# Moving the end-of-tile decay factor of the chunked recurrence from a subtract-then-exp pair onto the Scalar engine's affine exp

A Trainium2 kernel in raw Bass, reviewed for correctness before it was run.

## The reference

~~~python
import jax, jax.numpy as jnp
from jax import lax
import numpy as np
D_MODEL = 1024
BATCH = 1
SEQ = 2048
DEPTH = 1
DEC_BATCH = 8
DEC_SEQ = 4
PAST_LEN = 16384
PAGE_SIZE = 128
N_META = 16
D_MIX = D_MODEL
D_POOL = D_MIX // 2
D_REC = D_MIX - D_POOL
POOL_WINDOWS = (2, 4, 8, 16)
N_POOL_GROUPS = len(POOL_WINDOWS)
POOL_GROUP = D_POOL // N_POOL_GROUPS
POOL_BUF = max(POOL_WINDOWS) - 1
REC_HEAD_F = 128
N_REC_HEADS = D_REC // REC_HEAD_F
REC_HEAD_I = D_REC // N_REC_HEADS
REC_CHUNK = 64
D_FF = 2816
CONV_W = 3
D_IN = D_POOL + 4 * D_REC
EPS = 1e-6
kernel_name = 'hymba_pool_hgrn2_convffn_step'
def rmsnorm(x, g):
    xf = x.astype(jnp.float32)
    y = xf * lax.rsqrt(jnp.mean(xf * xf, axis=-1, keepdims=True) + EPS)
    return (y * g.astype(jnp.float32)).astype(x.dtype)
def pool_mix(u, prev, start, w_pool, scale):
    N, T, _ = u.shape
    uf = u.astype(jnp.float32)
    ext = jnp.concatenate([prev.astype(jnp.float32), uf], axis=1)
    c = jnp.concatenate([jnp.zeros((N, 1, D_POOL), jnp.float32), jnp.cumsum(ext, axis=1)], axis=1)
    pos = start + jnp.arange(T)
    P = POOL_BUF
    outs = []
    for gi, w in enumerate(POOL_WINDOWS):
        cs = c[:, :, gi * POOL_GROUP:(gi + 1) * POOL_GROUP]
        win_sum = cs[:, P + 1:P + 1 + T] - cs[:, P + 1 - w:P + 1 - w + T]
        cnt = jnp.minimum(pos + 1, w).astype(jnp.float32)
        outs.append(win_sum / cnt[None, :, None] - uf[:, :, gi * POOL_GROUP:(gi + 1) * POOL_GROUP])
    m = jnp.stack(outs, axis=2)
    y = jnp.einsum('ntgc,gcd->ntgd', m, w_pool.astype(jnp.float32)).reshape(N, T, D_POOL)
    y = y * scale.astype(jnp.float32)
    return y.astype(u.dtype), ext[:, -POOL_BUF:].astype(prev.dtype)
def gla_chunk(S, q, k, g, v):
    C = q.shape[2]
    G = jnp.cumsum(g, axis=2)
    causal = jnp.tril(jnp.ones((C, C), bool))
    diff = G[:, :, :, None, :] - G[:, :, None, :, :]
    decay = jnp.exp(jnp.where(causal[:, :, None], diff, -jnp.inf))
    A = jnp.einsum('nhtd,nhsd,nhtsd->nhts', q, k, decay)
    o = jnp.einsum('nhts,nhsv->nhtv', A, v) + jnp.einsum('nhtd,nhdv->nhtv', q * jnp.exp(G), S)
    G_last = G[:, :, -1:, :]
    S_new = jnp.exp(G_last[:, :, 0, :])[..., None] * S + jnp.einsum('nhsd,nhsv->nhdv', k * jnp.exp(G_last - G), v)
    return o, S_new
def hgrn2_mix(z, S0, lb, g_norm, lead):
    N, T, _ = z.shape
    zf = z.astype(jnp.float32)
    q, f, i, gate = jnp.split(zf, 4, axis=-1)
    q = jax.nn.silu(q) * REC_HEAD_F ** -0.5
    log_f = jnp.logaddexp(jnp.log(lb), jnp.log1p(-lb) + jax.nn.log_sigmoid(f))
    k = (1.0 - lb) * jax.nn.sigmoid(-f)
    heads = lambda a, d: a.reshape(N, T, N_REC_HEADS, d).transpose(0, 2, 1, 3)
    q, k, log_f = heads(q, REC_HEAD_F), heads(k, REC_HEAD_F), heads(log_f, REC_HEAD_F)
    v = heads(i, REC_HEAD_I)
    S = S0.astype(jnp.float32)
    o, S = gla_chunk(S, q[:, :, :lead], k[:, :, :lead], log_f[:, :, :lead], v[:, :, :lead])
    rest = T - lead
    if rest > 0:
        n_c = rest // REC_CHUNK
        blocks = lambda a: a[:, :, lead:].reshape(N, N_REC_HEADS, n_c, REC_CHUNK, a.shape[-1]).transpose(2, 0, 1, 3, 4)
        def step(S, xs):
            o_c, S = gla_chunk(S, *xs)
            return S, o_c
        S, o_rest = lax.scan(step, S, (blocks(q), blocks(k), blocks(log_f), blocks(v)))
        o_rest = o_rest.transpose(1, 2, 0, 3, 4).reshape(N, N_REC_HEADS, rest, REC_HEAD_I)
        o = jnp.concatenate([o, o_rest], axis=2)
    o = o.transpose(0, 2, 1, 3)
    o = o * lax.rsqrt(jnp.mean(o * o, axis=-1, keepdims=True) + EPS) * g_norm.astype(jnp.float32)
    o = o.reshape(N, T, D_REC) * jax.nn.silu(gate)
    return o.astype(z.dtype), S
def conv_ffn(h, prev, w_a, w_b, conv_w, conv_b, w_down):
    T = h.shape[1]
    a = h @ w_a
    b = h @ w_b
    ext = jnp.concatenate([prev.astype(a.dtype), a], axis=1)
    ac = conv_b + sum(conv_w[j] * ext[:, j:j + T] for j in range(CONV_W))
    y = (jax.nn.gelu(ac, approximate=False) * b) @ w_down
    return y, ext[:, -(CONV_W - 1):].astype(prev.dtype)
def trunk_layer(x, pool_prev, pool_start, S0, conv_prev, lead, n1, w_in, w_pool, pool_scale, lb, g_norm,
                w_out, n2, w_a, w_b, conv_w, conv_b, w_down):
    h = rmsnorm(x, n1)
    z = h @ w_in
    y_pool, pool_new = pool_mix(z[..., :D_POOL], pool_prev, pool_start, w_pool, pool_scale)
    y_rec, S_new = hgrn2_mix(z[..., D_POOL:], S0, lb, g_norm, lead)
    x = x + jnp.concatenate([y_pool, y_rec], axis=-1) @ w_out
    y_ffn, conv_new = conv_ffn(rmsnorm(x, n2), conv_prev, w_a, w_b, conv_w, conv_b, w_down)
    return x + y_ffn, pool_new, S_new, conv_new
def setup_inputs(seed: int = 0) -> dict:
    key = jax.random.key(seed)
    ks = jax.random.split(key, 21)
    nrm = lambda k, shape, s: jax.random.normal(k, shape, jnp.float32) * s
    return {
        'x_prompt': nrm(ks[0], (BATCH, SEQ, D_MODEL), 1.0),
        'x_sample': nrm(ks[1], (DEC_BATCH, DEC_SEQ, D_MODEL), 1.0),
        'state_pool': nrm(ks[2], (DEPTH, DEC_BATCH, POOL_BUF, D_POOL), 1.0),
        'state_rec': nrm(ks[3], (DEPTH, DEC_BATCH, N_REC_HEADS, REC_HEAD_F, REC_HEAD_I), 0.3),
        'state_conv': nrm(ks[4], (DEPTH, DEC_BATCH, CONV_W - 1, D_FF), 1.0),
        'meta_tokens': nrm(ks[5], (N_META, D_MODEL), 1.0),
        'norm1_g': 1.0 + nrm(ks[6], (DEPTH, D_MODEL), 0.02),
        'w_in': nrm(ks[7], (DEPTH, D_MODEL, D_IN), D_MODEL ** -0.5),
        'w_pool': nrm(ks[8], (DEPTH, N_POOL_GROUPS, POOL_GROUP, POOL_GROUP), POOL_GROUP ** -0.5),
        'pool_scale': 1.0 + nrm(ks[9], (DEPTH, D_POOL), 0.02),
        'lb_raw': nrm(ks[10], (DEPTH, D_REC), 0.1),
        'rec_norm_g': 1.0 + nrm(ks[11], (DEPTH, REC_HEAD_I), 0.02),
        'w_out': nrm(ks[12], (DEPTH, D_MIX, D_MODEL), D_MIX ** -0.5),
        'norm2_g': 1.0 + nrm(ks[13], (DEPTH, D_MODEL), 0.02),
        'w_a': nrm(ks[14], (DEPTH, D_MODEL, D_FF), D_MODEL ** -0.5),
        'w_b': nrm(ks[15], (DEPTH, D_MODEL, D_FF), D_MODEL ** -0.5),
        'conv_w': nrm(ks[16], (DEPTH, CONV_W, D_FF), CONV_W ** -0.5),
        'conv_b': nrm(ks[17], (DEPTH, D_FF), 0.01),
        'w_down': nrm(ks[18], (DEPTH, D_FF, D_MODEL), D_FF ** -0.5),
        'final_g': 1.0 + nrm(ks[19], (D_MODEL,), 0.02),
    }
def reference(x_prompt, x_sample, state_pool, state_rec, state_conv, meta_tokens, norm1_g, w_in, w_pool,
              pool_scale, lb_raw, rec_norm_g, w_out, norm2_g, w_a, w_b, conv_w, conv_b, w_down, final_g):
    lb_all = jnp.cumsum(jax.nn.softmax(lb_raw.astype(jnp.float32), axis=0), axis=0)
    lb_all = lb_all - lb_all[:1]
    B = x_prompt.shape[0]
    xp = jnp.concatenate([jnp.broadcast_to(meta_tokens[None].astype(x_prompt.dtype), (B, N_META, D_MODEL)), x_prompt], axis=1)
    xs = x_sample
    pool_p0 = jnp.zeros((B, POOL_BUF, D_POOL), state_pool.dtype)
    rec_p0 = jnp.zeros((B, N_REC_HEADS, REC_HEAD_F, REC_HEAD_I), jnp.float32)
    conv_p0 = jnp.zeros((B, CONV_W - 1, D_FF), state_conv.dtype)
    pool_p, rec_p, conv_p, pool_s, rec_s, conv_s = [], [], [], [], [], []
    for l in range(DEPTH):
        lp = (norm1_g[l], w_in[l], w_pool[l], pool_scale[l], lb_all[l], rec_norm_g[l], w_out[l], norm2_g[l],
              w_a[l], w_b[l], conv_w[l], conv_b[l], w_down[l])
        xp, pp, sp, cp = trunk_layer(xp, pool_p0, 0, rec_p0, conv_p0, N_META, *lp)
        xs, ps, ss, cs = trunk_layer(xs, state_pool[l], PAST_LEN, state_rec[l], state_conv[l], xs.shape[1], *lp)
        pool_p.append(pp); rec_p.append(sp.astype(state_rec.dtype)); conv_p.append(cp)
        pool_s.append(ps); rec_s.append(ss.astype(state_rec.dtype)); conv_s.append(cs)
    y_prompt = rmsnorm(xp, final_g)[:, N_META:]
    y_sample = rmsnorm(xs, final_g)
    return (y_prompt, y_sample, jnp.stack(pool_p), jnp.stack(rec_p), jnp.stack(conv_p),
            jnp.stack(pool_s), jnp.stack(rec_s), jnp.stack(conv_s))
_drawn_inputs = setup_inputs
def setup_inputs(seed=0):
    import zlib
    import numpy as np
    out = dict(_drawn_inputs(seed))
    spreads = {}
    factors = {'meta_tokens': 4.452,
     'pool_scale': 5.268,
     'rec_norm_g': 6.982,
     'norm2_g': 2.751,
     'conv_b': 8.0,
     'final_g': 2.843}
    for name, (base, spread) in spreads.items():
        noise = np.random.default_rng([zlib.crc32(name.encode()), seed]).standard_normal(out[name].shape)
        drawn = base * np.exp(spread * noise) if base else spread * noise
        out[name] = __import__('jax').numpy.asarray(drawn.astype(out[name].dtype))
    for name, factor in factors.items():
        out[name] = (out[name] * factor).astype(out[name].dtype)
    return out
~~~

## The kernel before

This version passed the check below.

Parts that the change does not touch are left out, as marked.

~~~python
from contextlib import ExitStack, contextmanager
import numpy as np
import concourse.bass as bass
from concourse import mybir
F32 = mybir.dt.float32
F32R = mybir.dt.float32r
ALU = mybir.AluOpType
ACT = mybir.ActivationFunctionType
P = 128
D_MODEL = 1024
SEQ = 2048
DEC_BATCH = 8
DEC_SEQ = 4
N_META = 16
D_POOL = 512
POOL_BUF = 15
HEADS = 4
D_FF = 2816
EPS = 1e-6
Q_SCALE = float(P) ** -0.5
WINDOWS = (2, 4, 8, 16)
SAMPLES = DEC_BATCH * DEC_SEQ
HEAD = N_META + SAMPLES
SEQS = 1 + DEC_BATCH
BLOCK = 512
BLOCKS = SEQ // BLOCK
TILES = BLOCK // P
WIDE = HEAD + BLOCK
SIDE = 64
CUT = HEAD + BLOCK // 2
FRONT, BACK = slice(0, CUT), slice(CUT, WIDE)
KD = D_MODEL // P
FT = D_FF // P
UNIT = 1024
UNITS = 96
U_F, U_Q, U_V, U_U, U_GATE, U_OUT, U_UP, U_DOWN = 0, 4, 8, 12, 16, 20, 28, 72
LEVELS = 7
HEAD_LEVELS = 4
EXT = POOL_BUF + N_META
NEXT_AT = 3
TOKEN_BANKS = ((0, 1), (2, 3), (4, 5), (6, 7))
FIRST_TOKEN_BANKS = ((2, 3), (1, 0), (5, 6), (7, 4))
FIRST_HALF_BANKS = (5, 6, 7, 4, 0)
CONV_OUT_BANKS = (3, 6, 7)
U_BEHIND = {0: 1, 2: 2, 4: 3}
POOLED_BEHIND = {0: 0, 1: 1, 3: 2, 10: 3}
GATE_BEHIND = ({5: 0, 7: 1, 8: 2, 10: 3}, {2: 1, 6: 2, 10: 3})
SILU_BEHIND = {10: 0, 11: 1, 12: 2, 13: 3}
PRODUCT_BEHIND = {12 + g: g for g in range(HEADS)}
LOW_BEHIND = ({13: (0,), 14: (1,), 15: (2, 3)}, {12 + g: (g,) for g in range(HEADS)})
CAST = range(4, 14)
AHEAD = [{TILES * (h - 1) - 2 + n: (h, (2 * n, 2 * n + 1)) for h in (2, 3) for n in range(4)}]
AHEAD.append({**AHEAD[0], **{3 * (h - 1) + n: (h, (3 * n, 3 * n + 1, 3 * n + 2)[:3 - n // 2]) for h in (1, 2) for n in range(3)}})
C_IDENT = 0
C_MASK = C_IDENT + P
C_RESET = C_MASK + (1 + LEVELS) * P
C_HMASK = C_RESET + WIDE
C_SEQ = C_HMASK + (1 + HEAD_LEVELS) * HEAD
C_COUNT = C_SEQ + SEQS
C_END = C_COUNT + len(WINDOWS) * N_META
# ... lines 61 to 91 left out
class Order:
    def __init__(self, engine, sem):
        self.engine, self.sem, self.base, self.n = engine, sem, 0, 0
    def mark(self, instruction):
        instruction.then_inc(self.sem, 1)
        self.n += 1
    def settle(self):
        self.engine.wait_ge(self.sem, self.base + self.n)
    @contextmanager
    def loop(self, lo, hi, marks):
# ... lines 102 to 107 left out
def trunk_step(nc, x_prompt, x_sample, state_pool, state_rec, state_conv, meta_tokens, vectors, w_in, w_pool,
               w_out, w_a, w_b, w_down, final_g, tables,
               y_prompt, y_sample, pool_prompt, rec_prompt, conv_prompt, pool_sample, rec_sample, conv_sample):
    with ExitStack() as ctx:
        def sb(name, shape, dt=F32):
            return ctx.enter_context(nc.sbuf_tensor(name, shape, dt))
        def sem(name):
            return ctx.enter_context(nc.semaphore(name))
# ... lines 116 to 118 left out
        with nc.sbuf_tensor("w_raw", [P, 4, 2, UNIT], F32) as w_raw:
# ... lines 120 to 123 left out
        w_split = nc.dram_tensor("w_split", [UNITS, P, 2 * UNIT], F32, kind="Internal").ap()
        with nc.sbuf_tensor("pooled", [P, HEADS, WIDE], F32) as pooled:
# ... lines 126 to 145 left out
        with nc.sbuf_tensor("h_side", [P, KD, 2 * SIDE], F32R) as h_side:
            pass
        arena = sb("arena", [P, 24956])
        ps = ctx.enter_context(nc.psum_tensor("ps", [P, 8, 512], F32))
# ... lines 150 to 243 left out
        pool_in_t, pool_in_taken, u_rows_t, u_rows_ready = (
            sem("pool_in_t"), sem("pool_in_taken"), sem("u_rows_t"), sem("u_rows_ready"))
        dec_ready, dec_exp, kd_ready, eg_ready, qe_ready, lv_ready = (
            sem("dec_ready"), sem("dec_exp"), sem("kd_ready"), sem("eg_ready"), sem("qe_ready"), sem("lv_ready"))
        a_done, a_masked, at_ready, kdt_done, kdt_ready, o_done, su_done, s_ready = (
            sem("a_done"), sem("a_masked"), sem("at_ready"), sem("kdt_done"), sem("kdt_ready"),
# ... lines 250 to 282 left out
        def kd_token(w, hd):
            return kd_tok[:, w, :] if w < 2 else kd_late[1 - hd][:, w - 2, :]
        def win(w):
            return slice(w * P, (w + 1) * P)
        def main(t):
# ... lines 288 to 296 left out
        def up_main(early, r, ab):
            front, back = up_banks(early, r, ab)
            if early:
                return [(ps[:, front, HEAD:CUT], slice(0, BLOCK // 2)), (ps[:, back, HEAD:CUT], slice(BLOCK // 2, BLOCK))]
            return [(ps[:, front:front + 2, HEAD:CUT], slice(0, BLOCK))]
        def like(t, piece):
            return t.rearrange("p (a n) -> p a n", a=2) if len(piece.shape) == 3 else t
        def down_bank(n, t, hd):
            return ((0, 1, 2, 5, 4), (3, 6, 7, 0, 1))[n][t] if hd else 4 * (1 - n) + t
        def next_rows_banks(t, hd):
            return (4, 5) if hd else (4 + 2 * (t % 2), 5 + 2 * (t % 2))
        def u_bank(g):
            return 6 + g % 2 if g else 3
        def y_bank(t, hd):
            return 6 + t % 2 if hd else 1 + 2 * (t % 2)
        def bank(half, tile):
            return (half * (TILES + 1) + tile) % 8
        def exponents(engine, out, g, half, size):
            o = out[:, 0:size].rearrange("p (n t) -> p n t", t=2 * half)
            gg = g[:, 0:size].rearrange("p (n t) -> p n t", t=2 * half)
            bb = gg[:, :, half - 1:half].broadcast_to([P, size // (2 * half), half])
            engine.tensor_tensor(o[:, :, 0:half], bb, gg[:, :, 0:half], ALU.subtract)
            return engine.tensor_tensor(o[:, :, half:2 * half], gg[:, :, half:2 * half], bb, ALU.subtract)
        def exponent(engine, b, h, i):
            g = g_t[:, h, HEAD:WIDE]
            if i == 1:
                if not (first(b) and h == 0):
                    engine.wait_ge(kd_ready, 4 * b + h)
            elif not (first(b) and h == 0 and i == 0):
                engine.wait_ge(lv_ready, LEVELS * (4 * b + h) + max(i - 1, 0))
            if i == LEVELS:
                gw = g.rearrange("p (w t) -> p w t", t=P)
                engine.tensor_tensor(dec[:, i % 2, :].rearrange("p (w t) -> p w t", t=P),
                                gw[:, :, P - 1:P].broadcast_to([P, TILES, P]), gw, ALU.subtract).then_inc(dec_ready, 1)
            else:
                exponents(engine, dec[:, i % 2, :], g, 2 ** i, BLOCK).then_inc(dec_ready, 1)
        @block.sync
        def _(sp):
            def split(u):
                return w_split[u] if isinstance(u, int) else w_split[bass.ds(u, 1)].rearrange("a p n -> (a p) n")
            def keep(slot, u):
                sp.wait_ge(w_ready, u + 1)
                sp.dma_start(split(u), w_both[:, slot].rearrange("p a n -> p (a n)").bitcast(F32)).then_inc(split_stored[slot], 16)
            def unit(b, slot, u, fours, dst, src, kept=None):
                if not (first(b) and isinstance(u, int) and u < 4):
                    sp.wait_ge(unit_done, b * UNITS + u - 3)
                    if first(b):
                        sp.wait_ge(split_stored[slot], 16 * fours)
                    elif isinstance(u, int) and u < 4:
                        sp.wait_ge(split_stored[slot], 16 * (UNITS // 4))
                if not first(b):
                    sp.dma_start(w_both[:, slot].rearrange("p a n -> p (a n)").bitcast(F32),
                                 split(u if kept is None else kept)).then_inc(w_loaded[slot], 16)
                    return
                sp.dma_start(dst, src).then_inc(w_loaded[slot], 16)
                if isinstance(u, int) and u == 3:
                    keep(0, 0)
                if not isinstance(u, int) or u >= 3:
                    keep((slot + 2) % 4, u - 2)
            def raw(slot, k):
                return w_raw[:, slot, 0, :].rearrange("p (k n) -> p k n", k=k)
            w_in_t = w_in.rearrange("(k p) n -> p k n", p=P)
            wout = w_out.rearrange("(k p) n -> p k n", p=P)
            wa = w_a.rearrange("(k p) n -> p k n", p=P)
            wb = w_b.rearrange("(k p) n -> p k n", p=P)
            wdown = w_down.rearrange("(k p) n -> p k n", p=P)
            def body(b):
# ... lines 364 to 390 left out
                for n in range(2):
                    cols = slice(n * 512, (n + 1) * 512)
                    for j in range(2):
# ... lines 394 to 396 left out
                        if (n, j) == (0, 1 if first(b) else 0):
# ... lines 398 to 401 left out
                            for t in () if final(b) else range(TILES):
                                sp.dma_start(x_next[:, t, :],
                                             x_prompt[bass.ds((b + 1) % BLOCKS * BLOCK + P * t, P), :]).then_inc(
                                                 x_next_loaded[t], 16)
                            sp.dma_start(fg, final_g.rearrange("(a d) -> a d", a=1).broadcast_to([P, D_MODEL])
                                         ).then_inc(fg_loaded, 16)
                    for s in range(4):
# ... lines 409 to 441 left out
            for t in range(TILES):
                rows = slice((BLOCKS - 1) * BLOCK + P * t, (BLOCKS - 1) * BLOCK + P * (t + 1))
                sp.wait_ge(front_out, t + 1)
                sp.dma_start(y_prompt[rows, 0:512], x_tok[:, t, 0:512]).then_inc(y_stored[t], 16)
                sp.wait_ge(out_ready, 4 * (BLOCKS - 1) + t + 1)
                sp.dma_start(y_prompt[rows, 512:1024], x_tok[:, t, 512:1024]).then_inc(y_stored[t], 16)
            for t in range(TILES):
                sp.wait_ge(y_stored[t], 16 * (BLOCKS + 1))
            sp.wait_ge(stored, 16 * (1 + HEADS + 2))
        @block.gpsimd
        def _(pool):
            own_high = 0
            def units(j):
                nonlocal own_high
                for s in range(4):
                    if 4 * j + s in CAST:
                        continue
                    pool.wait_ge(w_loaded[s], 16 * (j + 1))
                    if 4 * j + s == CAST[-1] + 1:
                        pool.wait_ge(w_ready, CAST[-1] + 1)
                    nc.gpsimd.tensor_scalar(w_hi[:, s, :], w_raw[:, s, 0, :], 1.0, 1.0, ALU.mult, ALU.mult).then_inc(
                        w_hi_ready, 1)
                    own_high += 1
                    pool.wait_ge(w_hi_ready, own_high)
                    nc.gpsimd.tensor_tensor(w_lo[:, s, :], w_raw[:, s, 0, :], w_hi[:, s, :].bitcast(F32),
                                            ALU.subtract).then_inc(w_ready, 1)
            def ahead(b):
                for h in (1, 2, 3) if first(b) else (2, 3):
                    if h == 1:
                        pool.wait_ge(rec_stored[0], 16 * HEADS // 2)
                    for i in range(1 + LEVELS):
                        exponent(pool, b, h, i)
            for j in range(U_OUT // 4):
                units(j)
            ahead(0)
            for j in range(U_OUT // 4, UNITS // 4):
                units(j)
            with pool.Fori(1, BLOCKS - 1) as b:
                ahead(b)
            ahead(BLOCKS - 1)
        @block.tensor
        def _(pe):
            def three(out, lhs, rhs, first, last):
                nc.tensor.matmul(out, lhs[0], rhs[0], start=first, stop=False)
                nc.tensor.matmul(out, lhs[1], rhs[0], start=False, stop=False)
                return nc.tensor.matmul(out, lhs[0], rhs[1], start=False, stop=last)
            def weights(b, u, s, fours):
                if first(b):
                    pe.wait_ge(w_ready, u + 1)
                else:
                    pe.wait_ge(w_loaded[s], 16 * (UNITS // 4 * b + fours + 1))
            def wslot(s, k):
                return [w[:, s, :].rearrange("p (k n) -> p k n", k=k) for w in (w_hi, w_lo)]
            def features(s, out, cols):
                w = wslot(s, KD)
                for k in range(KD):
                    last = three(out, (w[0][:, k, :], w[1][:, k, :]), (h_hi[:, k, cols], h_lo[:, k, cols]),
                                 k == 0, k == KD - 1)
                return last
            def high_features(s, out, cols):
                w = wslot(s, KD)
# ... lines 503 to 510 left out
            MAIN = slice(HEAD, WIDE)
# ... lines 512 to 673 left out
            def attention(b, hd):
                def scores(i):
# ... lines 676 to 678 left out
                    if w == 0:
                        pe.wait_ge(lv_ready, LEVELS * (4 * b + h + 1))
                    if not (isinstance(n, int) and n < 2):
                        pe.wait_ge(a_masked, n - 1)
# ... lines 683 to 701 left out
                def outputs(i):
# ... lines 703 to 711 left out
                    if not (isinstance(n, int) and n < 1):
                        pe.wait_ge(s_ready, n)
                    nc.tensor.matmul(o, qe[:, h % 2, win(w)], state[:, h, :], start=False, stop=True).then_inc(o_done, 1)
                    if w == 0:
                        pe.wait_ge(kdt_ready, 2 * (4 * b + h + 1))
# ... lines 717 to 1054 left out
        def _(act):
            own = Order(act, act_order)
            def square(x, t, n):
                if not (isinstance(n, int) and n == 0):
                    act.wait_ge(squared, n)
                nc.scalar.activation(junk, x[:, t, :], ACT.Square, accum_out=sumsq[:, t:t + 1]).then_inc(squared, 1)
            def head_square(n):
                act.wait_ge(squared, n)
                nc.scalar.activation(junk[0:HEAD, :], x_tok[0:HEAD, TILES, :], ACT.Square,
                                     accum_out=sumsq[0:HEAD, TILES:TILES + 1]).then_inc(hsquared, 1)
            def root_guess(v, out, ready, value, signal):
                act.wait_ge(ready, value)
                own.mark(nc.scalar.activation(out, v, ACT.Ln))
                own.settle()
                nc.scalar.activation(out, out, ACT.Exp, scale=-0.5).then_inc(signal, 1)
            def rows_hi(n, t, own_buffers=False):
                buf = t32_first[t] if own_buffers else t32
                for half in range(2):
                    act.wait_ge(t32_ready, 2 * (n + t) + half + 1)
                    nc.scalar.copy(h_hi[:, 4 * half:4 * half + 4, main(t)],
                                   buf[:, half, :].rearrange("p (k n) -> p k n", k=4)).then_inc(h_hi_ready, 1)
            def head_hi(w):
                act.wait_ge(ht32_ready, w + 1)
                nc.scalar.copy(h_hi[:, :, 0:HEAD], t32_head.rearrange("p (k n) -> p k n", k=KD)
                               ).then_inc(hh_hi_ready, 1)
            def cast(*units):
                for u in units:
                    act.wait_ge(w_loaded[u % 4], 16 * (u // 4 + 1))
                    nc.scalar.copy(w_hi[:, u % 4, :], w_raw[:, u % 4, 0, :]).then_inc(w_cast, 1)
            def decays(b, h, steps):
                for i in steps:
                    act.wait_ge(dec_ready, 8 * (4 * b + h) + i + 1)
                    nc.scalar.activation(dec[:, i % 2, :], dec[:, i % 2, :], ACT.Exp).then_inc(dec_exp, 1)
                    if i == LEVELS:
                        g = g_t[:, h, HEAD:WIDE]
                        if not (first(b) and h == 0):
                            act.wait_ge(s_ready, 16 * b if h < 2 else 16 * b + 4 * (h - 1))
                        nc.scalar.activation(g_end[:, h, :], g.rearrange("p (w t) -> p w t", t=P)[:, :, P - 1],
                                             ACT.Exp)
                        nc.scalar.activation(qe[:, h % 2, :], g, ACT.Exp).then_inc(eg_ready, 1)
            def head_decays(h):
                act.wait_ge(hdec_ready, h + 1)
                nc.scalar.activation(h_dec[h % 2], h_dec[h % 2], ACT.Exp).then_inc(hdec_exp, 1)
            def head_states(h):
                if h >= 2:
                    act.wait_ge(rec_stored[h % 2], 16 * (h // 2))
                act.dma_start(s0[h % 2], state_rec[:, h].rearrange("n d v -> d n v")).then_inc(rec_state_loaded[h % 2], 16)
            def head_states_out(h):
                act.wait_ge(hs_ready, h + 1)
                act.dma_start(rec_sample[:, h].rearrange("n d v -> d n v"), s0[h % 2]).then_inc(rec_stored[h % 2], 16)
            def head_recurrence(take_u):
                take_u(0)
                for h in range(HEADS):
                    act.wait_ge(hkdt_done, h + 1)
                    if h:
                        act.wait_ge(hs_done, h)
                    nc.scalar.copy(kd_tok[0:HEAD, 0, :], ps[0:HEAD, 5, 0:P]).then_inc(hkdt_ready, 1)
                    if h:
                        head_states_out(h - 1)
                    if h + 1 < HEADS:
                        head_decays(h + 1)
                    if h + 1 < HEADS:
                        head_states(h + 1)
                    act.wait_ge(hof_done, h + 1)
                    nc.scalar.copy(o_feat, ps[:, 4, 0:HEAD]).then_inc(hof_ready, 1)
                    act.wait_ge(ho_done, h + 1)
                    nc.scalar.copy(o_tok[0:HEAD, TILES, win(h)], ps[0:HEAD, 4, 0:P]).then_inc(ho_taken, 1)
                    act.wait_ge(ho_taken, h + 1)
                    if h:
                        act.wait_ge(ho_squared, h)
                    nc.scalar.activation(o_junk[0:HEAD, :], o_tok[0:HEAD, TILES, win(h)], ACT.Square,
                                         accum_out=osumsq[0:HEAD, TILES, h:h + 1]).then_inc(ho_squared, 1)
                    if h + 1 < HEADS:
# ... lines 1128 to 1143 left out
            def last_columns(b, pair):
# ... lines 1145 to 1157 left out
                def front(t):
                    act.wait_ge(last_roots, t // 2 + 1)
                    act.wait_ge(front_ready, t + 1)
                    nc.scalar.activation(x_tok[:, t, 0:512], x_tok[:, t, 0:512], ACT.Copy,
                                         scale=rstd[:, t:t + 1]).then_inc(front_out, 1)
                back_square(0)
                back_square(1)
# ... lines 1165 to 1171 left out
            def body(b, hd):
                lo = 0 if hd else HEAD
                one = tab[:, C_RESET + 1:C_RESET + 2]
                for h in range(HEADS):
                    u, r, l1, l2 = (t[:, h % 2, lo:WIDE] for t in (f_u, f_r, f_one, f_lb))
                    act.wait_ge(f_taken, 4 * b + h + 1)
                    if h >= 2:
                        act.wait_ge(g_ready, 4 * b + h - 1)
                    own.mark(nc.scalar.activation(u, u, ACT.Exp, scale=-1.0))
                    own.settle()
                    own.mark(nc.scalar.activation(l1, u, ACT.Ln, bias=one))
                    nc.scalar.activation(l2, u, ACT.Ln, scale=lb[:, 0, h:h + 1], bias=one).then_inc(f_ln, 1)
                    own.settle()
                    nc.scalar.activation(r, l1, ACT.Exp, scale=-1.0).then_inc(f_exp, 1)
                    if hd:
                        cast(*((4,), (5, 6), (7,), (8, 9))[h])
# ... lines 1188 to 1198 left out
                if hd:
# ... lines 1200 to 1202 left out
                    cast(12)
                    decays(b, 0, range(6, 1 + LEVELS))
                    cast(13)
                else:
                    for h in range(2):
                        decays(b, h, range(1 + LEVELS))
                if hd:
                    act.wait_ge(kd_ready, 1)
# ... lines 1211 to 1243 left out
                def pool_high(g):
                    act.wait_ge(pool_done, 4 * b + g + 1)
                    sc = vec[:, V_SCALE + g:V_SCALE + g + 1]
                    if hd:
                        nc.scalar.activation(h_side[:, g, SIDE:2 * SIDE], ps[:, 6, 0:SIDE], ACT.Copy, scale=sc)
                        nc.scalar.activation(h_hi[:, g, HEAD:CUT], ps[:, 6, HEAD:CUT], ACT.Copy, scale=sc)
                        nc.scalar.activation(h_hi[:, g, BACK], ps[:, 7, HEAD:CUT], ACT.Copy, scale=sc).then_inc(pool_hi, 1)
                    else:
                        nc.scalar.activation(h_hi[:, g, HEAD:WIDE], ps[:, 6 + g % 2, :], ACT.Copy,
                                             scale=sc).then_inc(pool_hi, 1)
                if hd:
                    act.wait_ge(pool_in_taken, 1)
# ... lines 1256 to 1277 left out
                for i in range(HEADS * TILES):
# ... lines 1279 to 1281 left out
                    act.wait_ge(o_done, n + 1)
                    nc.scalar.copy(o_tok[:, w, win(h)], ps[:, 4, 0:P]).then_inc(o_taken, 1)
                    act.wait_ge(o_taken, n + 1)
                    if not (isinstance(n, int) and n == 0):
# ... lines 1286 to 1339 left out
                def up_take(j, r, early, ready, value):
# ... lines 1341 to 1349 left out
                    nc.scalar.copy(a_ext[:, r, 2:2 + BLOCK], ps[:, r, :])
                    nc.scalar.activation(conv[:, r, :], ps[:, r, :], ACT.Identity, bias=bias, scale=w2).then_inc(
                        a_taken, 1)
                def head_take(j, r, early, bias, w2):
                    m = 2 * j + r
                    front = up_banks(early, r, 0)[0]
# ... lines 1356 to 1365 left out
                    own.settle()
                    nc.scalar.activation(hcv, hae[:, :, 2:2 + N_META], ACT.Identity, bias=bias, scale=w2).then_inc(
                        ha_taken, 1)
                    for piece, cols in up_main(early, r, 0):
# ... lines 1370 to 1469 left out
            def scaled(t):
                nc.scalar.activation(xn[:, t % 2, :], x_tok[:, t, :], ACT.Copy, scale=rstd[:, t:t + 1]).then_inc(xn_ready, 1)
            nc.scalar.preload_act_table_set("natural_log_exp_and_others")
            act.wait_ge(sums_cleared, 2)
# ... lines 1474 to 1479 left out
            act.wait_ge(vec_ready, 1)
            nc.scalar.activation(lb[:, 0, :], lb[:, 0, :], ACT.Exp).then_inc(lb_exp, 1)
            act.wait_ge(roots_ready, 1)
            scaled(0)
            scaled(1)
            act.wait_ge(xt_done, 2)
            nc.scalar.activation(xn[0:HEAD, 0, :], x_tok[0:HEAD, TILES, :], ACT.Copy,
                                 scale=rstd[0:HEAD, TILES:TILES + 1]).then_inc(hxn_ready, 1)
            rows_hi(0, 0, True)
            rows_hi(0, 1, True)
# ... lines 1490 to 1513 left out
        def _(dve):
# ... lines 1515 to 1537 left out
            def rows(n, w, x, t, bank0, ahead=True):
# ... lines 1539 to 1549 left out
                for half in range(2):
                    dve.wait_ge(h_hi_ready, 2 * (n + t) + half + 1)
                    v.tensor_tensor(h_lo[:, 4 * half:4 * half + 4, main(t)],
                                    t32[:, half, :].rearrange("p (k n) -> p k n", k=4),
                                    h_hi[:, 4 * half:4 * half + 4, main(t)].bitcast(F32),
                                    ALU.subtract).then_inc(h_ready, 1)
            def first_rows(n, w, t, banks):
                for half in range(2):
# ... lines 1558 to 1562 left out
            def first_low(n, t):
                for half in range(2):
                    dve.wait_ge(h_hi_ready, 2 * (n + t) + half + 1)
                    v.tensor_tensor(h_lo[:, 4 * half:4 * half + 4, main(t)],
                                    t32_first[t][:, half, :].rearrange("p (k n) -> p k n", k=4),
                                    h_hi[:, 4 * half:4 * half + 4, main(t)].bitcast(F32),
                                    ALU.subtract).then_inc(h_ready, 1)
            def head_scaled(w):
                v.tensor_scalar(xn[0:HEAD, w, :], x_tok[0:HEAD, TILES, :], rstd[0:HEAD, TILES:TILES + 1], None,
                                ALU.mult).then_inc(hxn_ready, 1)
            def head_rows(w):
                dve.wait_ge(hxt_done, (1, 3)[w])
                th = t32_head.rearrange("p (k n) -> p k n", k=KD)
                v.tensor_tensor(th, ps[:, w, 0:KD * HEAD].rearrange("p (k n) -> p k n", k=KD),
                                gain[w].unsqueeze(2).broadcast_to([P, KD, HEAD]), ALU.mult).then_inc(ht32_ready, 1)
            def head_low(w):
                th = t32_head.rearrange("p (k n) -> p k n", k=KD)
                dve.wait_ge(hh_hi_ready, (1, 3)[w])
                v.tensor_tensor(h_lo[:, :, 0:HEAD], th, h_hi[:, :, 0:HEAD].bitcast(F32), ALU.subtract).then_inc(hh_ready, 1)
            def gate_bounds():
                dve.wait_ge(lb_exp, 1)
# ... lines 1584 to 1681 left out
            def weight_low(*units):
                for u in units:
# ... lines 1684 to 1686 left out
                    v.tensor_tensor(w_lo[:, u % 4, :], w_raw[:, u % 4, 0, :], w_hi[:, u % 4, :].bitcast(F32),
                                    ALU.subtract).then_inc(w_ready, 1)
            def forget_gates(b, hd):
                lo = 0 if hd else HEAD
# ... lines 1691 to 1699 left out
                def cumulate(h):
# ... lines 1701 to 1706 left out
                    own.settle()
                    v.tensor_tensor_scan(g_t[:, h, c], reset[:, c], low, 0.0, ALU.mult, ALU.add).then_inc(g_ready, 1)
                def keys(h):
                    dve.wait_ge(f_exp, 4 * b + h + 1)
# ... lines 1711 to 1755 left out
            def pool_group(b, hd, g, between=None):
# ... lines 1757 to 1767 left out
                if hd:
# ... lines 1769 to 1778 left out
                    v.tensor_tensor(pooled[:, g, 0:N_META], s[:, 0, POOL_BUF:EXT], hu_ext[:, 0, POOL_BUF:EXT],
                                    ALU.subtract)
                    v.scalar_tensor_tensor(
                        out=pooled[:, g, N_META:HEAD].rearrange("p (n t) -> p n t", t=DEC_SEQ),
                        in0=s[:, 1:SEQS, POOL_BUF:POOL_BUF + DEC_SEQ], scalar=1.0 / w,
                        in1=hu_ext[:, 1:SEQS, POOL_BUF:POOL_BUF + DEC_SEQ], op0=ALU.mult, op1=ALU.subtract)
                if between:
                    between()
# ... lines 1787 to 1791 left out
                v.scalar_tensor_tensor(out=pooled[:, g, HEAD:WIDE], in0=s[:, POOL_BUF:POOL_BUF + BLOCK],
                                       scalar=1.0 / w, in1=ue[:, POOL_BUF:POOL_BUF + BLOCK], op0=ALU.mult,
                                       op1=ALU.subtract).then_inc(pooled_ready, 1)
            def pool_states():
                dve.wait_ge(pool_in_t, 1)
# ... lines 1797 to 1806 left out
            def head_exponents(h):
                g = g_t[:, h, 0:HEAD]
                gs = g[:, N_META:HEAD].rearrange("p (n t) -> p n t", t=DEC_SEQ)
                d = h_dec[h % 2]
                if h >= 2:
                    dve.wait_ge(hs_ready, h - 1)
                v.tensor_tensor(d[:, 0, 0:N_META], g[:, N_META - 1:N_META].broadcast_to([P, N_META]),
                                g[:, 0:N_META], ALU.subtract)
                v.tensor_tensor(d[:, 0, N_META:HEAD].rearrange("p (n t) -> p n t", t=DEC_SEQ),
                                gs[:, :, DEC_SEQ - 1:DEC_SEQ].broadcast_to([P, DEC_BATCH, DEC_SEQ]), gs,
                                ALU.subtract)
                last = v.tensor_copy(d[:, 1, :], g)
                for l in range(HEAD_LEVELS):
                    last = exponents(v, d[:, 2 + l, :], g, 2 ** l, HEAD if 2 ** l < DEC_SEQ else N_META)
                last.then_inc(hdec_ready, 1)
            def head_operands(h):
# ... lines 1823 to 1837 left out
            def head_attention():
                dve.wait_ge(v_taken, 4)
                for h in range(HEADS):
                    if h:
                        dve.wait_ge(hs_done, h)
                    for n0 in range(0, SEQS, 4):
                        m = min(4, SEQS - n0)
                        last = v.tensor_tensor(
                            v_seq[n0 // 4][0:HEAD, :, :],
                            v_tok[0:HEAD, TILES, win(h)].unsqueeze(1).broadcast_to([HEAD, m, P]),
                            tab[0:HEAD, C_SEQ + n0:C_SEQ + n0 + m].unsqueeze(2).broadcast_to([HEAD, m, P]), ALU.mult)
                    last.then_inc(v_seq_ready, 1)
                    dve.wait_ge(ha_done, h + 1)
# ... lines 1851 to 1870 left out
                                                  scalar=h_dec[h % 2][:, 1, c:c + 1],
                                                  in1=ps[:, 1 + i // 4, (i % 4) * P:(i % 4 + 1) * P], op0=ALU.mult,
                                                  op1=ALU.add)
                last.then_inc(hs_ready, 1)
            def level_operand(out, e, k, q, half, size):
                def halves(t):
                    t = t[:, 0:size].rearrange("p (n t) -> p n t", t=2 * half)
                    return t[:, :, 0:half], t[:, :, half:2 * half]
                (ol, orr), (el, er) = halves(out), halves(e)
                v.tensor_tensor(ol, halves(k)[0], el, ALU.mult)
                return v.tensor_tensor(orr, halves(q)[1], er, ALU.mult)
            def operand(b, h, i):
                q, k = q_t[:, h, HEAD:WIDE], k_t[:, h, HEAD:WIDE]
                n = 16 * b + (0 if h < 2 else 4 * (h - 1))
                if i in (0, LEVELS) and not (isinstance(n, int) and n == 0):
                    dve.wait_ge(su_done if i else a_done, n)
                if first(b) and h and i == LEVELS:
                    dve.wait_ge(kdt_done, h)
                dve.wait_ge(dec_exp, 8 * (4 * b + h) + i + 1)
                if i < LEVELS:
                    level_operand(m_lv[h % 2][:, i, :], dec[:, i % 2, :], k, q, 2 ** i, BLOCK).then_inc(lv_ready, 1)
                    return
                v.tensor_tensor(kd_at(h, first(b)), k, dec[:, i % 2, :], ALU.mult).then_inc(kd_ready, 1)
                dve.wait_ge(eg_ready, 4 * b + h + 1)
                v.scalar_tensor_tensor(out=qe[:, h % 2, :], in0=q, scalar=Q_SCALE, in1=qe[:, h % 2, :], op0=ALU.mult,
                                       op1=ALU.mult).then_inc(qe_ready, 1)
            def operands(b, h):
                dve.wait_ge(q_taken, 4 * b + 4)
                exponent(dve, b, h, 0)
                for i in range(1 + LEVELS):
                    if i < LEVELS:
                        exponent(dve, b, h, i + 1)
                    operand(b, h, i)
                    if first(b) and i in (2, 5, LEVELS):
                        weight_low({2: 11, 5: 12, LEVELS: 13}[i])
            def attention(b, hd):
                def masked(i):
                    n = 16 * b + i
                    dve.wait_ge(a_done, n + 1)
                    if not (isinstance(n, int) and n == 0):
                        dve.wait_ge(at_ready, n)
                    v.tensor_tensor(a_all, ps[:, 2 * (i % 2):2 * (i % 2) + 2, :].rearrange("p a b -> p (a b)"), masks,
                                    ALU.mult).then_inc(a_masked, 1)
                    dve.wait_ge(a_masked, n + 1)
                    if hd:
                        if n:
                            dve.wait_ge(o_done, n)
                        v.tensor_tensor(a_sum, a_all[:, 0:4 * P], a_all[:, 4 * P:8 * P], ALU.add).then_inc(at_ready, 1)
                        return
                    own.mark(v.tensor_tensor(a_all[:, 0:4 * P], a_all[:, 0:4 * P], a_all[:, 4 * P:8 * P], ALU.add))
                    own.settle()
                    dve.wait_ge(o_done, n - 1 if i else n)
                    v.tensor_tensor(a_two[:, i % 2, :], a_all[:, 0:2 * P], a_all[:, 2 * P:4 * P], ALU.add).then_inc(
                        at_ready, 1)
                masked(0)
                for i in range(HEADS * TILES):
                    h, w, n = i // TILES, i % TILES, 16 * b + i
                    if i + 1 < HEADS * TILES:
                        masked(i + 1)
                    dve.wait_ge(su_done, n + 1)
                    if not (isinstance(n, int) and n == 0):
# ... lines 1932 to 1942 left out
            def mixer_output(b, hd):
# ... lines 1944 to 1949 left out
                for t in (list(range(TILES)) if not hd else [TILES] + list(range(TILES))):
                    rows = slice(0, P) if t < TILES else slice(0, HEAD)
                    for h in range(HEADS):
                        ot = o_tok[rows, t, win(h)]
                        last = v.tensor_scalar(ot, ot, orstd[rows, 4 * t + h:4 * t + h + 1], None, ALU.mult)
                    if t < TILES:
# ... lines 1956 to 1963 left out
                for t in range(TILES):
# ... lines 1965 to 1967 left out
                    v.tensor_tensor(h_lo[:, 4:8, main(t)], yg[:, t, :].rearrange("p (k n) -> p k n", k=4),
                                    h_hi[:, 4:8, main(t)].bitcast(F32), ALU.subtract).then_inc(y_taken, 1)
                if hd:
                    hy = hyg.rearrange("p (k n) -> p k n", k=4)
# ... lines 1972 to 1976 left out
                    v.tensor_tensor(h_side[:, 4:8, HEAD:SIDE], hy[:, :, 0:rest],
                                    h_side[:, 4:8, SIDE:SIDE + rest].bitcast(F32), ALU.subtract)
                    v.tensor_tensor(h_side[:, 4:8, 0:HEAD], hy, h_side[:, 4:8, SIDE:SIDE + HEAD].bitcast(F32),
                                    ALU.subtract).then_inc(
                        hh_ready, 1)
            def half_residual(b, hd, n, unit, ready, hready):
# ... lines 1983 to 2185 left out
            own.settle()
            v.tensor_tensor(lb[:, 0, :], raw, lb[:, 3, :], ALU.subtract).then_inc(vec_ready, 1)
            first_norm()
            dve.wait_ge(tab_loaded, 16)
# ... lines 2190 to 2193 left out
def kernel(x_prompt, x_sample, state_pool, state_rec, state_conv, meta_tokens, norm1_g, w_in, w_pool, pool_scale,
# ... lines 2195 to 2212 left out
    aps = [nc.dram_tensor(name, a.shape, F32, kind="ExternalInput").ap() for name, a in arrays.items()]
    aps += [nc.dram_tensor(f"out_{name}", shape, F32, kind="ExternalOutput").ap() for name, shape in outs.items()]
# ... lines 2215 to 2220 left out
~~~

## The change

For each head, the last of eight decay steps needs exp(g_end − g) per 128-token tile. Until now Vector or GpSimd first wrote the difference into `dec`, and the Scalar engine took its exp in place. The change drops that subtraction and lets the Scalar engine form the exponent itself, with `scale=-1.0` and the tile's last column of `g` as a per-partition bias, in one ACTIVATE per tile. `dec_ready` then counts seven increments per head instead of eight, while `dec_exp` keeps eight.

~~~diff
--- before.py
+++ after.py
@@ -323,14 +323,9 @@
                 if not (first(b) and h == 0):
                     engine.wait_ge(kd_ready, 4 * b + h)
             elif not (first(b) and h == 0 and i == 0):
                 engine.wait_ge(lv_ready, LEVELS * (4 * b + h) + max(i - 1, 0))
-            if i == LEVELS:
-                gw = g.rearrange("p (w t) -> p w t", t=P)
-                engine.tensor_tensor(dec[:, i % 2, :].rearrange("p (w t) -> p w t", t=P),
-                                gw[:, :, P - 1:P].broadcast_to([P, TILES, P]), gw, ALU.subtract).then_inc(dec_ready, 1)
-            else:
-                exponents(engine, dec[:, i % 2, :], g, 2 ** i, BLOCK).then_inc(dec_ready, 1)
+            exponents(engine, dec[:, i % 2, :], g, 2 ** i, BLOCK).then_inc(dec_ready, 1)
         @block.sync
         def _(sp):
             def split(u):
                 return w_split[u] if isinstance(u, int) else w_split[bass.ds(u, 1)].rearrange("a p n -> (a p) n")
@@ -468,9 +463,9 @@
             def ahead(b):
                 for h in (1, 2, 3) if first(b) else (2, 3):
                     if h == 1:
                         pool.wait_ge(rec_stored[0], 16 * HEADS // 2)
-                    for i in range(1 + LEVELS):
+                    for i in range(LEVELS):
                         exponent(pool, b, h, i)
             for j in range(U_OUT // 4):
                 units(j)
             ahead(0)
@@ -1082,12 +1077,18 @@
                     act.wait_ge(w_loaded[u % 4], 16 * (u // 4 + 1))
                     nc.scalar.copy(w_hi[:, u % 4, :], w_raw[:, u % 4, 0, :]).then_inc(w_cast, 1)
             def decays(b, h, steps):
                 for i in steps:
-                    act.wait_ge(dec_ready, 8 * (4 * b + h) + i + 1)
-                    nc.scalar.activation(dec[:, i % 2, :], dec[:, i % 2, :], ACT.Exp).then_inc(dec_exp, 1)
-                    if i == LEVELS:
-                        g = g_t[:, h, HEAD:WIDE]
+                    g = g_t[:, h, HEAD:WIDE]
+                    if i < LEVELS:
+                        act.wait_ge(dec_ready, LEVELS * (4 * b + h) + i + 1)
+                        nc.scalar.activation(dec[:, i % 2, :], dec[:, i % 2, :], ACT.Exp).then_inc(dec_exp, 1)
+                    else:
+                        act.wait_ge(lv_ready, LEVELS * (4 * b + h) + i - 1)
+                        for w in range(TILES):
+                            last = nc.scalar.activation(dec[:, i % 2, win(w)], g[:, win(w)], ACT.Exp, scale=-1.0,
+                                                        bias=g[:, w * P + P - 1:w * P + P])
+                        last.then_inc(dec_exp, 1)
                         if not (first(b) and h == 0):
                             act.wait_ge(s_ready, 16 * b if h < 2 else 16 * b + 4 * (h - 1))
                         nc.scalar.activation(g_end[:, h, :], g.rearrange("p (w t) -> p w t", t=P)[:, :, P - 1],
                                              ACT.Exp)
@@ -1897,9 +1898,9 @@
             def operands(b, h):
                 dve.wait_ge(q_taken, 4 * b + 4)
                 exponent(dve, b, h, 0)
                 for i in range(1 + LEVELS):
-                    if i < LEVELS:
+                    if i + 1 < LEVELS:
                         exponent(dve, b, h, i + 1)
                     operand(b, h, i)
                     if first(b) and i in (2, 5, LEVELS):
                         weight_low({2: 11, 5: 12, LEVELS: 13}[i])
~~~

## The check

The check is the build for the chip, then a run in the instruction-level simulator with its race detector on. The run must end, and the outputs must be finite and agree with the reference within bounds. The ways it can end:

A. it passes
B. a data race: two accesses to the same memory (SBUF, PSUM or DRAM) that nothing orders, a PSUM bank conflict among them
C. a semaphore race: a wait that different increments can meet, or an increment or clear that is not ordered with a wait and can change what the wait sees
D. deadlock or hang: instructions wait on each other for ever, whether the build finds the cycle, the simulator stops, or the run times out
E. NaN or inf turns up in an output or on the way
F. wrong values: finite, but they differ from the reference by more than the check allows
G. a read of memory that was never written or still holds another tile's data, or an access out of bounds
H. the build refuses the kernel: no space, an operand or instruction that the hardware rules do not allow, or a check of the builder such as low-precision accumulation
I. the chip stops the program with an error

## The review, before the run

**Semaphore counts.**
- `dec_ready` has its only producer in `exponent`. Its callers now run i = 0..6: `range(LEVELS)` in `ahead`, and `exponent(dve, b, h, 0)` plus `if i + 1 < LEVELS` in `operands`. That is seven per head and 28 per block.
- Its only visible waiter is `decays`, with `LEVELS * (4 * b + h) + i + 1` for i < 7. For b=1, h=2, i=6 this is 49, exactly the seventh increment of head 6.
- `dec_exp` gets seven increments from the levels and one from `last.then_inc(dec_exp, 1)`, so `8 * (4 * b + h) + i + 1` in `operand` still matches.
- `lv_ready` and `kd_ready` keep their counts.

**The half `dec[:, 1]`, which deserves the least trust.** Step 7 now writes it from the Scalar engine with no `dec_ready` wait.
- The previous user is level 5. `operand(5)` reads it and raises `lv_ready` to 7·(4b+h)+6. The new wait is `LEVELS * (4 * b + h) + i - 1` with i=7, the same value, so the write follows the read.
- The next writer through `dec` is `exponent` i=1 of the next head. It waits `kd_ready >= 4b+h`, raised by `operand(7)` after `dec_exp` reached eight.
- `exponent` i=0 of the next head may run beside step 7, but it writes `dec[:, 0]`. It waits for all seven levels of the earlier head.

**Four ACTIVATEs, one increment.** Only the last tile signals. The Scalar queue is in order, and the kernel already relies on this for `g_end` before `qe`, and in `pool_high`.

**Reads of `g_t`.** Before step 7 the Scalar engine has waited on `dec_ready` for levels 0..6 of this head, and each increment comes from an instruction that read the same `g`. A later overwrite is no new risk, because the later `qe` ACTIVATE already read all of `g` and signals `eg_ready` after these reads.

**Two engines raising `dec_ready`.** Vector serves head 0 (and head 1 after the first block); GpSimd serves the rest. GpSimd's first exponent of a head waits for the previous head's `operand(6)`. That needed the Scalar engine's step 6, which had already consumed the seventh `dec_ready`. The return to Vector in the next block has the same chain, so no early increment can meet a wait.

**Deadlock.**
- Step 7 used to wait for exponent 7, which itself waited for `lv_ready` at +6. The new wait is that same dependency, made direct.
- The `AHEAD` groups `(6, 7)` leave level 5 in an earlier trip on Vector.
- In the first block, `cast(12)` precedes steps 6 and 7 and `weight_low(12)` follows `operand(5)`. `cast(13)` follows step 7 and `weight_low(13)` follows `operand(7)`. There is no cycle.
- GpSimd leaves `ahead` one step earlier. Its `units` are still held by `w_loaded`, whose loads wait for `unit_done` and `split_stored`.

**Shapes and operands.**
- `g` is [128, 512]; the bias columns are 127, 255, 383 and 511, each [128, 1] fp32.
- Output and input are both `win(w)`, and four tiles cover all 512 columns.
- The ScalarE page of the Trainium skill gives `func(scale * in + bias)` with a per-partition pointer bias, so this form is legal. Exp is already in the preloaded set.

**Numerics.** The result is exp(g_end − g), the same formula as before. `g` does not increase within a tile, since it sums log f, so the exponent is at most zero and cannot overflow. The affine step rounds once, like the old subtract.

**PSUM.** Not touched.

The remaining doubt is a use of `dec_ready` in omitted lines, or register pressure from the changed wait expressions. The same `LEVELS * (4 * b + h)` form is already used on other engines.

Chances: A 92%, B 2.5%, C 1%, D 2%, E 0.3%, F 1%, G 0.4%, H 0.7%, I 0.1%.

Forecast: A

## The result

The version passed the check. It also gave the right result on a Trainium2 chip.

## Which parts matter

Each of these was run through the same check:

- the change without its part at lines 327 to 332 (from `if i == LEVELS:`) of the kernel before: passed the check
- the change without its part at lines 472 to 472 (from `for i in range(1 + LEVELS):`) of the kernel before: failed with a data race ("RaceCondition: Single-core race (core 0) / WRITE(arena) without proper synchronization with prior op WRITE(arena) which is Activation instruction #140, but this WRITE is only synchronized with Activation instructions through #136. / Prior Instruction I-9341 : ACT Activation wait:S[lv_ready]>=13 out=[dt.float32@arena_set+19520:[[24956, 128], [1, 128]]] in=[dt.float32@arena_set+5088:[[24956, 128], [1, 128]], dt.float32@arena_set+5215:[[24956, 128], [1, 1]], -1, 0] func=ActivationFunctionType.Exp ")
- the change without its part at lines 1086 to 1089 (from `act.wait_ge(dec_ready, 8 * (4 * b + h) + i + 1)`) of the kernel before: deadlocked ("DeadlockException: Deadlock detected! / simulate(): machine quiescent with 33 timeline(s) still parked — deadlock: /   core 0 I-1011: parked on SemWait { wait: SyncWait { sync_type: semaphore, id: 109, ant_name: Some("w_ready"), wait_mode: sem_ge_imm, wait_value: Some(14), wait_reg: None }, receive_overhead_ns: 35 }")

## Why

The riskiest place is `dec[:, 1, :]` at step 7. The Scalar engine now writes that half without first waiting for a `dec_ready` increment. Two things must be finished first: the level-5 product that reads the half, and any other write to it.

**The reader before.** `operand(5)` is the sixth `lv_ready` increment of a head. `act.wait_ge(lv_ready, LEVELS * (4 * b + h) + i - 1)` with i = 7 asks for 7·(4b+h)+6, which is that increment. A threshold one lower would need only `operand(4)`. Step 6's `dec_ready` wait would not close that gap, because exponent 6 itself asks only for +5. The Scalar engine could then overwrite factors still being read (not run).

**The other writer.** With `range(LEVELS)` in `ahead`, GpSimd no longer writes step 7.
- The run that kept `range(1 + LEVELS)` failed with a write-against-write race. The prior write shown waits `S[lv_ready]>=13`, and 7·1+6 = 13, so it is step 7 of head 1 in the first block. Its bias at 5215 is its input at 5088 plus 127, the last column of its own tile, as for every tile; the wait it carries stands once in the code, directly before tile 0.
- The extra `exponent(pool, 0, 1, 7)` would wait for the same 13 and write the same half, so nothing would order the two. The message does not name the second writer's engine; this is read from the code.

**The next writer.** Level 1 of the next head waits `kd_ready`. `operand(7)` raises it only after `dec_exp` has reached eight for the head, and `last.then_inc(dec_exp, 1)` follows all four tiles in the Scalar engine's queue.

**Counts.** `dec_ready` gets seven increments per head, and the waits use `LEVELS * (4 * b + h) + i + 1`. The stride of eight stays right for `dec_exp`, since the Scalar engine still signals eight times.

**The old `decays` against seven increments** deadlocked. The code gives this order:
- On the Scalar engine, `decays(b, 0, range(6, 1 + LEVELS))` stands before `cast(13)`. Its step 7 would wait for `dec_ready` 8.
- On Vector, head 0 gives seven increments. `operand(7)`, which needs the eighth `dec_exp`, stands before `weight_low(13)`.
- On GpSimd, `units(3)` stands before `ahead(0)`. At unit 14 it waits for `w_ready` 14.

The eighth `dec_ready` would have to come from GpSimd's head 1 in `ahead(0)`. GpSimd waits for unit 13's low part, Vector for the Scalar engine, and the Scalar engine for GpSimd. The printed `SemWait` on `w_ready` for 14 agrees with this. It does not name its engine, and other waits in the code also reach 14 for unit 13. In the version that passed, step 7 of head 0 waits for Vector's `operand(5)` instead of an eighth `dec_ready`, so this ring does not form.

**The branch left in `exponent`.** The run that kept `if i == LEVELS:` passed. After the change no shown call passes i = 7, so removing the branch is tidying. The callers' ranges and the rewritten `decays` carry the change.

**Values.** Scale −1 and the bias column `w * P + P - 1` give exp(g_end − g) for each tile. The bias is one value per partition, so each tile needs its own ACTIVATE. A single bias column for all four tiles would give wrong factors (not run).

The evidence does not test the threshold −1 or the four-tile split separately. It also gives no timing, so whether the change is faster is not settled.

## On a chip

A simulator pass does not by itself settle how the chip's table-driven exp rounds: the Trainium skill's ScalarE page measures errors of up to 165 ULP and says the affine is a single fused rounding. Here the version also gave the right result on a Trainium2 chip, so that is answered for the inputs used. Nothing shown covers other inputs or repeated runs.

## The review in hindsight

The forecast was right. The deciding step set the new threshold, 7·(4b+h)+6, against the increment that `operand(5)` raises, and then followed the next write of the half through `kd_ready`. The race in the run that kept GpSimd's eighth step shows that this half was the right place to distrust.

The count of seven `dec_ready` against eight `dec_exp` was also worked out per head. The run with the old `decays` confirms that the waits had to change with the producers.

The deadlock section said that GpSimd's `units` "are still held by `w_loaded`" and did not mention its wait for `w_ready` 14 at unit 14, which stands before `ahead(0)`. With the old `decays`, that wait is GpSimd's part of the closed ring. The omission did not affect the verdict, because step 7 of head 0 in the first block waits for Vector's `operand(5)` and needs nothing from GpSimd's `ahead(0)`.

## What to carry to other kernels

When one step of a producer–consumer chain moves to the consumer's engine, change the producer's trip count, the consumer's stride and the buffer-free wait together; leaving out the first gave a race here, and leaving out the consumer's part gave a deadlock. Check that the new writer is ordered after the buffer's last reader and last write, and after the producer of every operand it now reads itself. A missing increment may be supplied later by another engine, which would let the wait pass for the wrong step or, as here, close a ring, so check what that engine must pass first in its own code order.
